# A change to a kernel

A Trainium2 kernel in raw Bass. Each change is traced through the code before it is run; then its result is given, and at the end why.

## The inputs

From the reference program:

~~~python
D_MODEL = 1024
BATCH = 1
SEQ = 1024
DEPTH = 1
DEC_BATCH = 8
DEC_SEQ = 8
PAST_LEN = 1024
PAGE_SIZE = 128
M_HEADS = 4
M_DK = 128
M_DV = 128
M_QK_WIDTH = M_HEADS * M_DK
M_WIDTH = M_HEADS * M_DV
MLSTM_CHUNK = 64
A_GROUPS = ((128, 1), (512, 4), (2048, 16))
A_HPG = 4
A_HD = 64
A_HEADS = len(A_GROUPS) * A_HPG
A_WIDTH = A_HEADS * A_HD
A_OUT_WIDTH = A_HPG * A_HD
A_BLOCK = 128
ROPE_THETA = 10000.0
D_FF = 2816
EPS = 1e-6
COL_SIZES = (M_QK_WIDTH, M_QK_WIDTH, M_WIDTH, M_HEADS, M_HEADS, M_WIDTH,
             A_WIDTH, A_WIDTH, A_WIDTH, D_MODEL, D_MODEL)
D_IN = sum(COL_SIZES)
kernel_name = "mlstm_dilated_swa_gated_macaron_step"
F32 = jnp.float32
_drawn_inputs = setup_inputs
def setup_inputs(seed: int = 0) -> dict:
    key = jax.random.key(seed)
    ks = jax.random.split(key, 32)
    def nrm(k, shape, scale):
        return jax.random.normal(k, shape, F32) * scale
    def gain(k, shape):
        return 1.0 + 0.02 * jax.random.normal(k, shape, F32)
    win_shape = lambda w: (DEPTH, DEC_BATCH, min(w, PAST_LEN), 2, A_HPG, A_HD)
    return {
        "x_prompt": nrm(ks[0], (BATCH, SEQ, D_MODEL), 1.0),
        "x_sample": nrm(ks[1], (DEC_BATCH, DEC_SEQ, D_MODEL), 1.0),
        "state_mlstm_C": nrm(ks[2], (DEPTH, DEC_BATCH, M_HEADS, M_DV, M_DK), 0.5),
        "state_mlstm_n": nrm(ks[3], (DEPTH, DEC_BATCH, M_HEADS, M_DK), 0.5),
        "state_mlstm_m": nrm(ks[4], (DEPTH, DEC_BATCH, M_HEADS), 1.0),
        "cache_win128_kv": nrm(ks[5], win_shape(A_GROUPS[0][0]), 1.0),
        "cache_win512_kv": nrm(ks[6], win_shape(A_GROUPS[1][0]), 1.0),
        "cache_win2048_kv": nrm(ks[7], win_shape(A_GROUPS[2][0]), 1.0),
        "g_ffn1": gain(ks[8], (DEPTH, D_MODEL)),
        "w1_gate": nrm(ks[9], (DEPTH, D_MODEL, D_FF), D_MODEL ** -0.5),
        "w1_up": nrm(ks[10], (DEPTH, D_MODEL, D_FF), D_MODEL ** -0.5),
        "w1_down": nrm(ks[11], (DEPTH, D_FF, D_MODEL), D_FF ** -0.5),
        "g_mix": gain(ks[12], (DEPTH, D_MODEL)),
        "w_in": nrm(ks[13], (DEPTH, D_MODEL, D_IN), D_MODEL ** -0.5),
        "b_igate": nrm(ks[14], (DEPTH, M_HEADS), 0.1),
        "b_fgate": 3.0 + 3.0 * jax.random.uniform(ks[15], (DEPTH, M_HEADS), F32),
        "g_mhead": gain(ks[16], (DEPTH, M_WIDTH)),
        "w_up_m": nrm(ks[17], (DEPTH, M_WIDTH, D_MODEL), M_WIDTH ** -0.5),
        "w_up_a": nrm(ks[18], (DEPTH, A_OUT_WIDTH, D_MODEL), A_OUT_WIDTH ** -0.5),
        "w_out": nrm(ks[19], (DEPTH, D_MODEL, D_MODEL), D_MODEL ** -0.5),
        "g_ffn2": gain(ks[20], (DEPTH, D_MODEL)),
        "w2_gate": nrm(ks[21], (DEPTH, D_MODEL, D_FF), D_MODEL ** -0.5),
        "w2_up": nrm(ks[22], (DEPTH, D_MODEL, D_FF), D_MODEL ** -0.5),
        "w2_down": nrm(ks[23], (DEPTH, D_FF, D_MODEL), D_FF ** -0.5),
        "g_final": gain(ks[24], (D_MODEL,)),
    }
def setup_inputs(seed=0):
    import zlib
    import numpy as np
    out = dict(_drawn_inputs(seed))
    spreads = {}
    factors = {'g_ffn1': 4.366,
     'g_mhead': 48.738,
     'g_ffn2': 7.614,
     'g_final': 8.134,
     'cache_win128_kv': 8.0,
     'cache_win512_kv': 8.0,
     'cache_win2048_kv': 8.0,
     'w_up_a': 4.216}
    for name, (base, spread) in spreads.items():
        noise = np.random.default_rng([zlib.crc32(name.encode()), seed]).standard_normal(out[name].shape)
        drawn = base * np.exp(spread * noise) if base else spread * noise
        out[name] = jnp.asarray(drawn.astype(out[name].dtype))
    for name, factor in factors.items():
        out[name] = (out[name] * factor).astype(out[name].dtype)
    return out
~~~

## The kernel

This version passes the check below. Parts that the changes do not touch are left out, as marked.

~~~python
from contextlib import ExitStack
import numpy as np
import concourse.bass as bass
from concourse import mybir
F32 = mybir.dt.float32
F32R = mybir.dt.float32r
BF16 = mybir.dt.bfloat16
ALU = mybir.AluOpType
ACT = mybir.ActivationFunctionType
AX = mybir.AxisListType
P = 128
D = 1024
KT = D // P
SEQ, NB, T = 1024, 8, 8
SAMP = NB * T
TOK = SEQ + SAMP
F = 2816
FFN_ITERS = F // (2 * P)
CHUNKS = ((0, 384), (384, 384), (768, TOK - 768))
NC = len(CHUNKS)
H = 4
DK = 128
HD = 64
# ... lines 24 to 35 left out
PU_F = 6 * FFN_ITERS
PU_UP = PU_F + 20 * NC
PU_FFN2 = PU_UP + KT * NC
AU_IF = 24 * FFN_ITERS
AU_V = AU_IF + NC
AU_OUT = AU_V + 5 * 9
AU_FFN2 = AU_OUT + KT * NC
# ... lines 43 to 48 stand in the diff
PAIRS_BEFORE = (0, PU_F, PU_FFN2, PU_FFN2 + 6 * FFN_ITERS)
C_ONES, C_ID, C_G, C_GM, C_EPS, C_ONE, C_BI, C_BF, C_MS, C_N = 0, 128, 256, 288, 292, 293, 294, 295, 296, 297
M_CAUSAL, M_SAMPLE, M_BLOCK, M_N = 0, 128, 192, 200
A_BAND, A_PAIR, A_ID, A_SAMP, A_N = 0, 256, 384, 512, 512 + 1176
SROW = H * T
KEYS_S = 128 + 512 + 512 + 24
SC_WIDTH = (152, 512, 512)
SC_KEY = (0, 152, 664)
# ... lines 57 to 63 left out
UNITS = attention_units()
NU = len(UNITS)
# ... lines 66 to 69 left out
def program(nc, stream, xT, cols, masks, amasks, cos_t, sin_t, state_in, m_in, kc_in, vc_in,
            y_out, c_out, m_out, cs_out, ms_out, kr_out, va_out):
    dram = lambda name, shape: nc.dram_tensor(name, shape, F32).ap()
    zqko = dram("zqko", (12, P, TOK))
    zgate = dram("zgate", (16, P, TOK))
    qr = dram("qr", (G, 2, P, TOK))
    x_kept = dram("x_kept", (P, KT, TOK))
# ... lines 77 to 79 left out
    rows = dram("rows", (3, H, TOK))
    mix = dram("mix", (6, P, TOK))
    o_att = dram("o_att", (SEQ, G, H, HD + 2))
    ctx = ExitStack()
    with ctx:
        at = [16512]
        def place(name, shape, dt=F32, offset=None):
            size = int(np.prod(shape[1:])) * (2 if dt == BF16 else 4)
            size = -(-size // 32) * 32
            o = at[0] if offset is None else offset
            t = nc.alloc_sbuf_tensor_at(name, shape, dt, offset=o)
            if offset is None:
                at[0] += size
            return t
        def overlay(base):
            o = [base]
            def put(name, shape, dt=F32):
                t = place(name, shape, dt, o[0])
                o[0] += -(-int(np.prod(shape[1:])) * (2 if dt == BF16 else 4) // 32) * 32
                assert o[0] <= 229344, (name, o[0])
                return t
            return put
# ... lines 102 to 113 left out
        TEMP = at[0]
        put = overlay(TEMP)
# ... lines 116 to 118 left out
        put = overlay(TEMP)
        stage = put("stage", [P, 2, 2, 384])
        svm = put("svm", [P, 2, 2, DK + 1])
# ... lines 122 to 128 stand in the diff
        sint = put("sint", [P, TOK])
# ... lines 130 to 132 left out
        gna = put("gna", [32, W32])
# ... lines 134 to 138 left out
        lrow = put("lrow", [1, 2, 32])
# ... lines 140 to 145 stand in the diff
            for t, name in ((qT, "qT"), (kT, "kT"), (nM, "nM"), (nm, "nm"), (Wd, "Wd"), (qw, "qw")):
                t.append(put(f"{name}{s}", [P, TOK]))
            v1.append(put(f"v1_{s}", [P, 9, DK + 1]))
            for t, name in ((hn, "hn"), (oT, "oT")):
                t.append(put(f"{name}{s}", [P, TOK]))
            Cs.append(put(f"Cs{s}", [P, NB, DK + 1]))
        ss = put("ss", [P, TOK])
        Cp = put("Cp", [P, 2, DK + 1])
        kw = put("kw", [P, 2, DK])
# ... lines 155 to 164 stand in the diff
        qn = put("qn", [P, SAMP])
        put = overlay(16512)
        aqk = put("aqk", [HD, 2, 2, H, SEQ])
        aq, ak = aqk[:, :, 0], aqk[:, :, 1]
        av = put("av", [P, 2, NBLK, H * (HD + 1)])
        ap_ = put("ap_", [P, 2, 512])
# ... lines 171 to 178 stand in the diff
        sqs = put("sqs", [P, G, 2, SAMP])
        sks = put("sks", [P, G, 2, SAMP])
        vnw = put("vnw", [G * T, NB, H * (HD + 1)])
# ... lines 182 to 185 left out
        put = overlay(16512)
# ... lines 187 to 195 left out
        oacc = put("oacc", [P, 2, H, HD + 1])
# ... lines 197 to 207 stand in the diff
        acc_free = sem("acc_free")
        acc_full = sem("acc_full")
        acthi_done = sem("acthi_done")
        amb_ready = sem("amb_ready")
        arg_ready = sem("arg_ready")
        as_full = sem("as_full")
        att_const = sem("att_const")
# ... lines 215 to 217 left out
        c_out_ = [sem(f"c_out_{i}") for i in range(2)]
# ... lines 219 to 225 left out
        exp_ready = sem("exp_ready")
        gM_ready = sem("gM_ready")
        gate_full = sem("gate_full")
# ... lines 229 to 235 left out
        head_done = sem("head_done")
# ... lines 237 to 243 stand in the diff
        hn_ready = sem("hn_ready")
        ht_ready = sem("ht_ready")
        idb_ready = sem("idb_ready")
        if_staged = sem("if_staged")
        if_stored = sem("if_stored")
        kw_ready = sem("kw_ready")
        mg_hid = sem("mg_hid")
        mg_ready = sem("mg_ready")
        mix_const = sem("mix_const")
# ... lines 253 to 256 left out
        mx_hid = sem("mx_hid")
        mx_in = [sem(f"mx_in{i}") for i in range(4)]
        mx_ready = sem("mx_ready")
# ... lines 260 to 266 left out
        p_ready = sem("p_ready")
        pair_free = sem("pair_free")
        pm_ready = sem("pm_ready")
        pt_full = sem("pt_full")
        pt_ready = sem("pt_ready")
# ... lines 272 to 274 left out
        rs_read = sem("rs_read")
# ... lines 276 to 288 left out
        soT_ready = sem("soT_ready")
# ... lines 290 to 298 left out
        ss_full = sem("ss_full")
        st_full = sem("st_full")
        std_ready = sem("std_ready")
        stored = [sem(f"stored{i}") for i in range(2)]
# ... lines 303 to 306 left out
        up_full = sem("up_full")
# ... lines 308 to 320 left out
        def _(sp):
# ... lines 322 to 347 left out
            def load_keys(g):
                s = g % 2
                for half in range(2):
                    for dst, src in ((aq, qr), (ak, kr_out)):
                        sp.dma_start(dst[32 * half:32 * half + 32, s],
                                     src[g, half, :, 0:SEQ].rearrange("(h p) t -> p h t", h=H)).then_inc(att_in[s], 16)
            sp.wait_ge(x_saved, 48)
            sp.wait_ge(h_ready, 48)
            sp.wait_ge(stored[0], 16 * 18)
            sp.wait_ge(stored[1], 16 * 18)
            load_keys(0)
            sp.wait_ge(up_full, PU_UP)
            sp.wait_ge(stored[0], 16 * 30)
            sp.wait_ge(stored[1], 16 * 30)
# ... lines 362 to 374 stand in the diff
                                 (kT[s][:], zqko[4 + h]), (qT[s][:], zqko[h]),
                                 (nm[s][:], rows[1, h].unsqueeze(0).to_broadcast([P, TOK])),
                                 (v1[s][:, 0:8], vm[0:SEQ, h].rearrange("(n p) e -> p n e", p=P)),
                                 (v1[s][0:SAMP, 8], vm[SEQ:TOK, h])):
# ... lines 379 to 383 left out
            def load_values(g):
                s = g % 2
                if g == 0:
                    sp.dma_start(av[:, s], va_out[0:SEQ, g].rearrange("(n p) e -> p n e", p=P)).then_inc(att_in[s], 16)
                elif g == 1:
                    v = va_out[0:SEQ, g].rearrange("(q p r) e -> r p q e", p=P, r=4)
                    for r in range(4):
                        sp.dma_start(av[:, s, 2 * r:2 * r + 2], v[r]).then_inc(att_in[s], 16)
# ... lines 392 to 398 stand in the diff
            load_values(1)
            load_head(1)
            load_late(1)
            last_of = [max(u for u, x_ in enumerate(UNITS) if x_[0] == g) for g in range(G)]
            def store_outputs(u):
                g, blk, h0, nh, nk = UNITS[u]
# ... lines 405 to 437 left out
            for w in range(9 * H):
# ... lines 439 to 451 left out
                if h > 0 and c == 6:
# ... lines 453 to 457 left out
                    else:
                        sp.wait_ge(cs_outd, 16 * h)
                        sp.dma_start(smk[:], amasks[0:SROW, A_SAMP:A_N]).then_inc(s_const, 16)
# ... lines 461 to 465 left out
            sp.dma_start(mix[H - 1], ss[:]).then_inc(hm_out, 16)
            sp.wait_ge(hm_out, 16 * H)
            sp.wait_ge(cs_outd, 16 * H)
# ... lines 469 to 474 stand in the diff
                    load_values_s(n)
# ... lines 476 to 478 left out
                if n >= 2:
                    sp.wait_ge(yT_ready, n - 1)
# ... lines 481 to 496 stand in the diff
            sp.wait_ge(soT_ready, NB)
            for h in range(H):
                sp.dma_start(mix[4 + h // 2, 64 * (h % 2):64 * (h % 2) + 64, SEQ:TOK],
                             soT[:, h].rearrange("d b t -> d (b t)")).then_inc(s_out, 16)
            sp.wait_ge(c_out_[0], 16 * 4)
            sp.wait_ge(c_out_[1], 16 * 4)
# ... lines 503 to 518 stand in the diff
                for j in range(3):
                    slab_behind(3 * i + j, j)
            for c in range(NC):
                a, w = CHUNKS[c]
# ... lines 523 to 540 left out
        def _(pe):
            ones = con[:, C_ONES:C_ONES + P]
            ident = con[:, C_ID:C_ID + P]
# ... lines 544 to 603 left out
            for s in range(5):
# ... lines 605 to 619 left out
                if s == 0:
                    for c, (a, w) in enumerate(CHUNKS):
                        v = if_unit(c)
                        pe.wait_ge(acc_free, v + 1)
                        products(bank(4 + v % 4, w), lambda k: (
                            whi[:, S_IF % 3, k * 256:k * 256 + P], wlo[:, S_IF % 3, k * 256:k * 256 + P],
                            h_hi[:, k, a:a + w], h_lo[:, k, a:a + w]), KT).then_inc(acc_full, 1)
            pe.wait_ge(std_ready, 6)
            with pe.Fori(0, 3) as i:
                for j in range(6):
                    pe.wait_ge(slab_ready, 6 * i + (S_F + j + 1))
                    for c in range(NC):
# ... lines 632 to 637 stand in the diff
                    pair_unit(j, c, PU_F + 54 + 3 * j + c, (3 * j + c) % 2)
                    if c == 0:
                        release(gate_full, PU_F + 54 + 3 * j + 1)
            release(up_full, PU_UP)
# ... lines 642 to 644 left out
            def scores(w):
# ... lines 646 to 649 left out
                if w == 0:
                    pe.wait_ge(pair_free, PU_UP + 2)
# ... lines 652 to 688 left out
            def states(w):
# ... lines 690 to 692 left out
                if c < 8:
# ... lines 694 to 696 left out
                    pe.matmul(ps[:, 3, 0:DK + 1], kw[:, w % 2, :], v1[s][:, c, :], start=True, stop=True).then_inc(cu_full, 1)
                else:
                    pe.wait_ge(cp_ready, 8 * h + 8)
                    for q in range(NB):
# ... lines 701 to 704 left out
                        pe.matmul(ps[:, 3 - q % 2, 0:DK + 1], kw[0:SAMP, w % 2, :], vex[:, q, :],
                                  start=True, stop=True).then_inc(su_full, 1)
# ... lines 707 to 716 stand in the diff
                if g == 1:
# ... lines 718 to 720 left out
            def att_scores(u):
                g, blk, h0, nh, nk = UNITS[u]
                s = g % 2
                if u == 0:
                    pe.wait_ge(amb_ready, 1)
                if u == 0 or UNITS[u - 1][0] != g:
                    pe.wait_ge(att_in[s], ATT_IN[g])
                if u >= 2:
                    pe.wait_ge(p_ready, u - 1)
# ... lines 730 to 744 left out
            def att_values(u):
                g, blk, h0, nh, nk = UNITS[u]
# ... lines 747 to 776 left out
            for c in range(NC):
                norm_head(H - 1, c)
            def s_scores(b):
# ... lines 780 to 786 stand in the diff
                pe.wait_ge(s_const, S_CONST)
                pe.wait_ge(s_in[b % 3], 16 * (b // 3 + 1))
                for i, wd in enumerate(SC_WIDTH):
# ... lines 790 to 799 left out
            def s_turn(b):
# ... lines 801 to 803 left out
                for i in range(9):
                    a = 0 if i == 0 else 152 + (i - 1) * P
# ... lines 806 to 811 stand in the diff
                    pe.wait_ge(so_ready, b)
# ... lines 813 to 815 left out
            def s_out_turn(b):
                pe.wait_ge(so_ready, b + 1)
                if b >= 1:
                    pe.wait_ge(soT_ready, b)
# ... lines 820 to 842 left out
            pe.wait_ge(soT_ready, NB)
            jm = [(S_UP + i) % 3 for i in range(3)]
            for c, (a, w) in enumerate(CHUNKS):
                pe.wait_ge(mx_ready, 6 * (c + 1))
                for d in range(KT):
                    unit = PU_UP + KT * c + d
                    par = d % 2
                    pe.wait_ge(pair_free, unit + 1)
                    for k0, nk, full, half in ((0, 4, gate_full, 0), (4, 2, up_full, 1)):
# ... lines 852 to 858 stand in the diff
                j = (S_OUT + s) % 3
                pe.wait_ge(slab_ready, S_OUT + s + 1)
                for c, (a, w) in enumerate(CHUNKS):
                    pe.wait_ge(pair_free, PU_UP + KT * (c + 1) + 2)
                    for dd in range(2):
                        v = AU_OUT + 6 * s + 2 * c + dd
                        pe.wait_ge(acc_free, v + 1)
                        products(bank(4 + v % 4, w), lambda k: (
                            whi[:, j, k * 256 + dd * P:k * 256 + (dd + 1) * P], wlo[:, j, k * 256 + dd * P:k * 256 + (dd + 1) * P],
                            h_hi[:, k, a:a + w], h_lo[:, k, a:a + w]), KT).then_inc(acc_full, 1)
# ... lines 869 to 875 left out
        def _(act):
            eps = con[:, C_EPS:C_EPS + 1]
# ... lines 878 to 908 left out
            def ffn(n):
                pu, fu = (0, 0) if n == 0 else (PU_FFN2, 6 * FFN_ITERS)
                with act.Fori(0, FFN_ITERS) as i:
                    for j in range(2):
                        for c, (a, w) in enumerate(CHUNKS):
                            k = 3 * j + c
                            par = k % 2
                            act.wait_ge(gate_full, 6 * i + (pu + k + 1))
                            act.activation(silu[:, par, 0:w], bank(2 * par, w), ACT.Silu).then_inc(silu_done, 1)
                            act.wait_ge(mul_done, 6 * i + (fu + k + 1))
                            act.activation(act_hi[:, j, a:a + w], bank(2 * par + 1, w), ACT.Copy).then_inc(acthi_done, 1)
# ... lines 920 to 924 left out
            norm(1, lambda c: act.wait_ge(acc_free, 4 + AU_IF - 16 + 8 * c))
# ... lines 926 to 931 stand in the diff
                    rws, tok = (slice(0, P), slice(t * P, (t + 1) * P)) if t < 8 else (slice(SAMP, P), slice(SEQ, TOK))
# ... lines 933 to 937 left out
                if s == 0:
                    for c, (a, w) in enumerate(CHUNKS):
                        act.wait_ge(if_staged, c + 1)
                        act.dma_start(zif[:, a:a + w], zif_s[:, c, 0:w]).then_inc(if_stored, 16)
# ... lines 942 to 949 left out
            def plain(u, kind, pair, c):
                a, w = CHUNKS[c]
                par = u % 2
                if u >= 2:
                    act.wait_ge(stored[par], 16 * (u // 2))
                for half, full in ((0, gate_full), (1, up_full)):
                    act.wait_ge(full, PU_F + u + 1)
                    ins = act.activation(stage[:, par, half, 0:w], bank(2 * par + half, w),
# ... lines 958 to 967 left out
            act.activation(gl[:], ge[:], ACT.Ln, bias=con[0:32, C_ONE:C_ONE + 1]).then_inc(gl_ready, 1)
# ... lines 969 to 972 left out
            act.dma_start(lastrow[0].unsqueeze(1), scan_b[:, 1, 191:192]).then_inc(grow_io, 16)
            act.dma_start(lastrow[1].unsqueeze(1), scan_g[:, 1, 191:192]).then_inc(grow_io, 16)
            act.wait_ge(grow_io, 32)
            act.dma_start(lrow[:], lastrow.unsqueeze(0)).then_inc(grow_io, 16)
            for j in range(6):
                for c, (a, w) in enumerate(CHUNKS):
                    u = 18 + 3 * j + c
                    act.wait_ge(rope_ready, 3 * j + c + 1)
# ... lines 981 to 991 stand in the diff
                    r = slice(8 * h, 8 * h + 8)
# ... lines 993 to 1025 stand in the diff
                if c < 8:
                    act.activation(kw[:, w % 2, :], ps[:, 0, 0:P], ACT.Copy,
                                   scale=ecol[:, h % 2, 2, c:c + 1]).then_inc(kw_ready, 1)
                else:
                    act.activation(kw[0:SAMP, w % 2, :], ps[0:SAMP, 0, 0:P], ACT.Copy).then_inc(kw_ready, 1)
            def head_squares(h):
# ... lines 1032 to 1034 left out
                act.activation(ss[:], hn[h % 2][:], ACT.Square).then_inc(sqh_ready, 1)
# ... lines 1036 to 1042 stand in the diff
            def att_exps(u):
                g, blk, h0, nh, nk = UNITS[u]
# ... lines 1045 to 1048 left out
                for i in range(nh):
                    ins = act.activation(ap_[:, u % 2, i * wd:(i + 1) * wd], ps[:, 4 + u % 2, i * wd:(i + 1) * wd], ACT.Exp,
                                         bias=amx[:, u % 4, i:i + 1])
                ins.then_inc(p_ready, 1)
            def att_copy(u):
# ... lines 1054 to 1056 left out
                act.activation(apt[:, u % 2, :], ps[:, 6, :], ACT.Copy).then_inc(pt_ready, 1)
# ... lines 1058 to 1063 stand in the diff
                    keys(w + 1)
                if w < NU:
                    att_copy(w)
                if w + 1 < NU:
# ... lines 1068 to 1073 left out
                    exps(h + 1)
# ... lines 1075 to 1080 stand in the diff
                    act.wait_ge(st_full, b - 1)
                for i, wd in enumerate(SC_WIDTH):
                    ins = act.activation(spx[:, b % 2, SC_KEY[i]:SC_KEY[i] + wd], ps[0:SROW, i, 0:wd], ACT.Exp,
                                         bias=smx[:, b % 2, 3:4])
# ... lines 1085 to 1101 stand in the diff
            act.wait_ge(ms_stored, 16)
        @block.vector
        def _(dve):
            steps = [0]
            def link(ins):
                steps[0] += 1
                ins.then_inc(dve_step, 1)
                dve.wait_ge(dve_step, steps[0])
            dve.sem_inc(acc_free, 4)
            dve.sem_inc(pair_free, 2)
# ... lines 1112 to 1114 left out
            def norm(n, x_done):
                gains = con[:, C_G + 8 * n:C_G + 8 * n + 8]
                def scaled(c, k):
# ... lines 1118 to 1129 left out
                    ins = dve.scalar_tensor_tensor(htmp[:, q % 2, 0:w], x[:, k, a:a + w], gains[:, k:k + 1],
# ... lines 1131 to 1147 left out
            def ffn(n, norm_step):
# ... lines 1149 to 1155 left out
                def activations(i):
                    for j in range(2):
                        for c, (a, w) in enumerate(CHUNKS):
                            k = 3 * j + c
                            par = k % 2
# ... lines 1161 to 1237 left out
            for j in range(6):
                for c, (a, w) in enumerate(CHUNKS):
# ... lines 1240 to 1242 left out
                    A, B = bank(2 * par, w), bank(2 * par + 1, w)
# ... lines 1244 to 1255 left out
            for c in range(NBLK):
                link(dve.tensor_tensor(mtmp[:, c, :], mrow[:, :, c], lr[:, 1, :, c], ALU.max))
                ins = dve.tensor_tensor(mrow[:, :, c + 1], mtmp[:, c, :], lr[:, 0, :, c], ALU.add)
# ... lines 1259 to 1267 left out
            def args(h):
                s = h % 2
                dve.wait_ge(head_in[s], HEAD_IN * (h // 2 + 1))
                blocks = lambda t: t[:, 0:SEQ].rearrange("p (c t) -> p c t", t=P)
                samples = lambda t: t[:, SEQ:TOK].rearrange("p (b t) -> p b t", t=T)
                nMp, nMs = blocks(nM[s][:]), samples(nM[s][:])
                for c in range(NBLK):
                    dve.scalar_tensor_tensor(Wd[s][:, c * P:(c + 1) * P], nMp[:, c, :], gcol[:, c, h:h + 1],
                                             msk[:, M_CAUSAL:M_CAUSAL + P], ALU.add, ALU.add)
                dve.scalar_tensor_tensor(Wd[s][0:SAMP, SEQ:TOK], nM[s][0:SAMP, SEQ:TOK], gcol[0:SAMP, 8, h:h + 1],
                                         msk[0:SAMP, M_SAMPLE:M_SAMPLE + SAMP], ALU.add, ALU.add)
                dve.tensor_tensor(blocks(qw[s][:]), nMp, mpb[:, h, :].unsqueeze(2).to_broadcast([P, 8, P]), ALU.add)
                dve.tensor_tensor(samples(qw[s][:]), nMs, msb[:, h, :].unsqueeze(2).to_broadcast([P, 8, T]), ALU.add)
                dve.tensor_tensor(ecol[:, s, 0, :], mpb[:, h, :], nMp[:, :, P - 1], ALU.add)
                dve.tensor_tensor(ecol[:, s, 1, :], msb[:, h, :], nMs[:, :, T - 1], ALU.add)
                dve.tensor_tensor(ecol[:, s, 2, :], gcol[:, 0:8, h], nMp[:, :, P - 1], ALU.add)
                link(dve.tensor_tensor(own[:, s, :], nMs[0:SAMP, :, T - 1], msk[0:SAMP, M_BLOCK:M_BLOCK + NB], ALU.mult))
                link(dve.tensor_reduce(wsc[:, s, 0:1], own[:, s, :], AX.X, ALU.add))
                dve.tensor_tensor(wsc[:, s, 1:2], wsc[:, s, 0:1], gcol[0:SAMP, 8, h:h + 1], ALU.add).then_inc(arg_ready, 1)
            def queries(h):
                s = h % 2
                dve.wait_ge(exp_ready, h + 1)
                dve.tensor_tensor(qw[s][:], qT[s][:], qw[s][:], ALU.mult).then_inc(qw_ready, 1)
            def sample_parts(h):
# ... lines 1292 to 1298 left out
                for b in range(NB):
                    ins = dve.tensor_scalar(vex[:, b, :], v1[s][0:SAMP, 8, :], own[:, s, b:b + 1], None, ALU.mult)
                ins.then_inc(samp_ready, 1)
            def weights(w):
                h, c = divmod(w, 9)
# ... lines 1304 to 1310 stand in the diff
                                  ALU.mult).then_inc(pm_ready, 1)
# ... lines 1312 to 1345 left out
            def finish(h):
                dve.wait_ge(rs_ready, h + 1)
                link(dve.scalar_tensor_tensor(ss[:], hn[h % 2][:], con[:, C_GM + h:C_GM + h + 1], ss[:], ALU.mult, ALU.mult))
                dve.tensor_tensor(ss[:], ss[:], oT[h % 2][:], ALU.mult).then_inc(head_done, 1)
            def att_max(u):
                nh = UNITS[u][3]
                dve.wait_ge(as_full, u + 1)
                if u >= 4:
                    dve.wait_ge(o_ready, u - 3)
                dve.tensor_reduce(amx[:, u % 4, 0:nh], ps[:, 4 + u % 2, :].rearrange("p (h k) -> p h k", h=nh), AX.X, ALU.max,
                                  negate=True).then_inc(mx_full, 1)
            def att_out(u):
                nh = UNITS[u][3]
                dve.wait_ge(ov_full, u + 1)
                if u >= 2:
# ... lines 1361 to 1374 stand in the diff
                    weights(w + 1)
                if w + 1 < NU:
                    att_max(w + 1)
# ... lines 1378 to 1382 left out
                if c == 8:
                    sample_states(h)
                    if h + 1 < H:
                        queries(h + 1)
                if w < NU:
                    att_out(w)
                if c == 4 and h > 0:
# ... lines 1390 to 1396 stand in the diff
            for r in range(2):
                for p in range(2):
                    h, rw = 2 * p + r, slice(64 * r, 64 * r + 64)
# ... lines 1400 to 1405 stand in the diff
                for i, wd in enumerate(SC_WIDTH):
# ... lines 1407 to 1448 left out
            def c_out(n):
                s = n % 2
                dve.wait_ge(yt_full, n + 1)
                if n >= 2:
                    dve.wait_ge(c_out_[s], 16 * (n // 2))
# ... lines 1454 to 1456 left out
            for b in range(NB):
# ... lines 1458 to 1461 left out
                if b + 1 < NB:
                    group_weights(b + 1)
                    s_max(b + 1)
                if b > 0:
# ... lines 1466 to 1483 stand in the diff
                    dve.wait_ge(sg_in[n % 2], 16 * (n // 2 + 1))
                    dve.wait_ge(gate_full, PU_UP + n + 1)
# ... lines 1486 to 1488 left out
                    dve.wait_ge(up_full, PU_UP + n + 1)
                    dve.tensor_tensor(B, B, sgate[:, n % 2, 1, 0:w], ALU.mult).then_inc(sg_read, 1)
                    dve.wait_ge(sg_read, n + 1)
                    dve.tensor_tensor(B, B, mgt[:, 0:w], ALU.add).then_inc(mg_ready, 1)
# ... lines 1493 to 1500 stand in the diff
                        d = 2 * s + dd
                        dve.wait_ge(acc_full, v + 1)
                        dve.tensor_tensor(x[:, d, a:a + w], bank(4 + v % 4, w), x[:, d, a:a + w], ALU.add).then_inc(acc_free, 1)
# ... lines 1504 to 1507 left out
def constants():
    ident = np.eye(P, dtype=np.float32)
    t = np.arange(P)
    masks = np.zeros((P, M_N), np.float32)
# ... lines 1512 to 1529 left out
    half = HD // 2
# ... lines 1531 to 1534 left out
def kernel(x_prompt, x_sample, state_mlstm_C, state_mlstm_n, state_mlstm_m,
# ... lines 1536 to 1540 left out
    A = np.asarray
    f32 = np.float32
    ident, masks, am, cos_t, sin_t = constants()
# ... lines 1544 to 1587 left out
    m_in = np.ascontiguousarray(A(state_mlstm_m)[0].T)
# ... lines 1589 to 1597 left out
    ins = dict(stream=stream, xT=xT, cols=cols, masks=masks, amasks=am, cos_t=cos_t, sin_t=sin_t,
               state_in=state_in, m_in=m_in, kc_in=kc_in, vc_in=vc_in)
# ... lines 1600 to 1602 left out
    ins = {k: np.ascontiguousarray(v) for k, v in ins.items()}
    args = [nc.dram_tensor(k, v.shape, F32, kind="ExternalInput").ap() for k, v in ins.items()]
# ... lines 1605 to 1619 left out
~~~

## The check

Each version is built for the chip and then run in the instruction-level simulator with its race detector on. The run must end, and the outputs must be finite and agree with the reference within bounds. A version can fail by a data race, a semaphore race, a deadlock, NaN or inf, wrong values, a read of memory that it has not written, or a refusal by the build. The simulator fills memory that was never written with NaN and refuses most reads of bytes that still belong to an earlier tile.

## Change 1, to the kernel above

~~~diff
--- before.py
+++ after.py
@@ -43,6 +43,8 @@
 AU_END = AU_FFN2 + 24 * FFN_ITERS
 def v_unit(s, t):
     return AU_IF + 9 * s + t + (NC if s else 0)
+def sums_bank(h, c):
+    return 0 if h < H - 1 else 4 + c
 def if_unit(c):
     return AU_IF + 9 + c
 SUM_BANK = (0, 2, 3)
@@ -122,7 +124,14 @@
         sva = put("sva", [P, 2, H, HD + 1])
         at[0] = TEMP + 10496
         silu = place("silu", [P, 2, 384])
-        zif_s = place("zif_s", [8, NC, 384], F32, at[0] - 3072)
+        zif_s = place("zif_s", [8, NC, 384], F32, TEMP)
+        assert at[0] <= 229344
+        at[0] = TEMP + 10496 + 3072
+        msk = place("msk", [P, M_N])
+        gcol = place("gcol", [P, 9, H])
+        mpb = place("mpb", [P, H, 8])
+        msb = place("msb", [P, H, NB])
+        amb = place("amb", [P, 384], BF16)
         assert at[0] <= 229344
         put = overlay(ACTS)
         cost = put("cost", [P, TOK])
@@ -140,6 +149,7 @@
         mrow = put("mrow", [1, H, NBLK + 1])
         mtmp = put("mtmp", [1, NBLK, H])
         mcol = put("mcol", [32, 1])
+        amf = put("amf", [P, 384])
         put = overlay(MIX)
         qT, kT, nM, nm, v1, Wd, qw, hn, oT, Cs = ([] for _ in range(10))
         for s in range(2):
@@ -155,10 +165,6 @@
         Pm = put("Pm", [P, 2, P])
         vex = put("vex", [SAMP, NB, DK + 1])
         den = put("den", [P, P])
-        msk = put("msk", [P, M_N])
-        gcol = put("gcol", [P, 9, H])
-        mpb = put("mpb", [P, H, 8])
-        msb = put("msb", [P, H, NB])
         ecol = put("ecol", [P, 2, 3, 8])
         own = put("own", [SAMP, 2, 8])
         wsc = put("wsc", [SAMP, 2, 2])
@@ -171,8 +177,6 @@
         apt = put("apt", [P, 2, 512])
         ao = put("ao", [P, 2, H, HD + 2])
         amx = put("amx", [P, 4, 4])
-        amf = put("amf", [P, A_SAMP])
-        amb = put("amb", [P, 384], BF16)
         put = overlay(MIX)
         kc = [put("kc0", [P, 2, 1152])]
         vc = [put("vc0", [P, 9, H * (HD + 1)])]
@@ -197,11 +201,14 @@
         yat = put("yat", [P, 2, H * HD])
         yT = put("yT", [P, 2, 2, P])
         put = overlay(ACTS)
-        mx_hi = put("mx_hi", [P, 6, 384], F32R)
-        mx_lo = put("mx_lo", [P, 6, 384], F32R)
+        mx_hi = [put("mx_hi0", [P, 6, 384], F32R)]
+        mx_lo = [put("mx_lo0", [P, 6, 384], F32R)]
         mxin = put("mxin", [P, 4, 384])
         sgate = put("sgate", [P, 2, 2, 384])
         mgt = put("mgt", [P, 384])
+        put = overlay(16512)
+        mx_hi.append(put("mx_hi1", [P, 6, 384], F32R))
+        mx_lo.append(put("mx_lo1", [P, 6, 384], F32R))
         ps = nc.alloc_psum_tensor("ps", [P, 8, 512], F32)
         bank = lambda b, w: ps[:, b, 0:w]
         sem = lambda name: ctx.enter_context(nc.semaphore(name))
@@ -237,7 +244,11 @@
         head_in = [sem(f"head_in{i}") for i in range(2)]
         late_in = [sem(f"late_in{i}") for i in range(2)]
         x_saved = sem("x_saved")
+        gt_full = sem("gt_full")
+        gcol_ready = sem("gcol_ready")
+        wd_ready = sem("wd_ready")
         x_back = sem("x_back")
+        x_back2 = sem("x_back2")
         hhi_ready = sem("hhi_ready")
         hi_split = sem("hi_split")
         hm_out = sem("hm_out")
@@ -362,13 +373,8 @@
             sp.wait_ge(v_stored[0], 16 * 23)
             sp.wait_ge(v_stored[1], 16 * 22)
             sp.wait_ge(grows_out, 16 * (1 + 24))
-            sp.dma_start(msk[:], masks).then_inc(mix_const, 16)
-            for h in range(H):
-                sp.dma_start(gcol[:, 0:8, h], rows[2, h, 0:SEQ].rearrange("(n p) -> p n", p=P),
-                             allow_slow_non_contiguous=True).then_inc(mix_const, 16)
+            sp.wait_ge(amb_ready, 1)
             sp.dma_start(gcol[0:SAMP, 8, :], rows[2, :, SEQ:TOK].rearrange("h p -> p h"), allow_slow_non_contiguous=True).then_inc(mix_const, 16)
-            sp.dma_start(mpb[:], m_out[:, 0:8].unsqueeze(0).to_broadcast([P, H, 8])).then_inc(mix_const, 16)
-            sp.dma_start(msb[:], m_in.unsqueeze(0).to_broadcast([P, H, NB])).then_inc(mix_const, 16)
             def load_head(h):
                 s = h % 2
                 for dst, src in ((nM[s][:], rows[0, h].unsqueeze(0).to_broadcast([P, TOK])),
@@ -392,7 +398,6 @@
                 else:
                     sp.dma_start(av[:, s], va_out[0:SEQ, g].rearrange("(i u) e -> i u e", u=8)).then_inc(att_in[s], 16)
             load_head(0)
-            sp.dma_start(amf[:], amasks[:, 0:A_SAMP]).then_inc(att_const, 16)
             load_values(0)
             load_late(0)
             load_keys(1)
@@ -469,6 +474,12 @@
             sp.wait_ge(cp_out, 16 * H)
             for s in range(2):
                 sp.wait_ge(o_stored[s], 16 * len(UNITS[s::2]))
+            def load_branch(c, k):
+                a, w = CHUNKS[c]
+                n = 6 * c + k
+                if n >= 4:
+                    sp.wait_ge(mx_ready, n - 3)
+                sp.dma_start(mxin[:, n % 4, 0:w], mix[k, :, a:a + w]).then_inc(mx_in[n % 4], 16)
             for n in range(NB):
                 if n > 0:
                     load_keys_s(n)
@@ -481,16 +492,13 @@
                     sp.dma_start(mix[4:6, :, (n - 2) * P:(n - 1) * P].rearrange("j p t -> p j t"),
                                  yT[:, n % 2]).then_inc(c_out_[n % 2], 16)
                     slab_behind(S_UP + n - 2, (S_UP + n - 2) % 3)
-            def load_branches(c):
-                a, w = CHUNKS[c]
-                for k in range(6):
-                    n = 6 * c + k
-                    if n >= 4:
-                        sp.wait_ge(mx_ready, n - 3)
-                    sp.dma_start(mxin[:, n % 4, 0:w], mix[k, :, a:a + w]).then_inc(mx_in[n % 4], 16)
-            sp.wait_ge(c_out_[0], 16 * 3)
-            sp.wait_ge(c_out_[1], 16 * 3)
-            load_branches(0)
+                if n == 5:
+                    sp.wait_ge(c_out_[0], 16 * 2)
+                    sp.wait_ge(c_out_[1], 16 * 2)
+                    for k in range(4):
+                        load_branch(0, k)
+            load_branch(0, 4)
+            load_branch(0, 5)
             for n in range(NBLK - 2, NBLK):
                 sp.wait_ge(yT_ready, n + 1)
                 sp.dma_start(mix[4:6, :, n * P:(n + 1) * P].rearrange("j p t -> p j t"), yT[:, n % 2]).then_inc(c_out_[n % 2], 16)
@@ -503,16 +511,18 @@
             sp.wait_ge(s_out, 16 * H)
             for c in range(NC):
                 a, w = CHUNKS[c]
-                if c > 0:
-                    load_branches(c)
                 for d in range(KT):
                     n = KT * c + d
                     if n >= 2:
                         sp.wait_ge(sg_read, n - 1)
                     sp.dma_start(sgate[:, n % 2, :, 0:w],
                                  zgate.rearrange("(j d) p t -> d p j t", j=2)[d, :, :, a:a + w]).then_inc(sg_in[n % 2], 16)
-                    if n == 2:
-                        sp.dma_start(x[:], x_kept).then_inc(x_back, 16)
+                    if c + 1 < NC and d >= 2:
+                        load_branch(c + 1, d - 2)
+                    if n == KT * 2 + 2:
+                        sp.wait_ge(up_full, PU_UP + KT * 2)
+                        sp.dma_start(x[:, 0:2], x_kept[:, 0:2]).then_inc(x_back, 16)
+                        sp.dma_start(x[:, 2:KT], x_kept[:, 2:KT]).then_inc(x_back2, 16)
             for s in range(S_UP + 6, 3 * (-(-(S_UP + 6) // 3))):
                 slab_behind(s, s % 3)
             with sp.Fori(-(-(S_UP + 6) // 3), SLABS // 3) as i:
@@ -632,6 +642,8 @@
                         pair_unit(j % 3, c, 18 * i + (PU_F + 3 * j + c), (3 * j + c) % 2)
                         if c == 0:
                             release(gate_full, 18 * i + (PU_F + 3 * j + 1))
+            pe.wait_ge(gM_ready, 1)
+            pe.transpose(ps[:, 4, 0:32], gna[:, 0:P], ident[0:32, 0:32]).then_inc(gt_full, 1)
             for j in range(2):
                 pe.wait_ge(slab_ready, S_F + 18 + j + 1)
                 for c in range(NC):
@@ -707,10 +719,12 @@
             def norm_head(h, c):
                 a, w = CHUNKS[c]
                 pe.wait_ge(sqh_ready, h + 1)
-                pe.wait_ge(kw_ready, min(9 * (h + 1) + c + 3, 9 * H))
-                if h == H - 1 and c > 0:
-                    pe.wait_ge(rs_read, 3 * h + c)
-                pe.matmul(bank(0, w), ones, ss[:, a:a + w], start=True, stop=True).then_inc(ss_full, 1)
+                if h < H - 1:
+                    pe.wait_ge(kw_ready, 9 * (h + 1) + c + 3)
+                else:
+                    pe.wait_ge(p_ready, NU)
+                    pe.wait_ge(pt_ready, NU)
+                pe.matmul(bank(sums_bank(h, c), w), ones, ss[:, a:a + w], start=True, stop=True).then_inc(ss_full, 1)
             def tokens(t, g, blk, n=1):
                 if g == 0:
                     return t[:, blk * P:(blk + n) * P]
@@ -780,7 +794,7 @@
                 if b == 0:
                     pe.wait_ge(sqb_ready, 1)
                     pe.wait_ge(o_ready, NU)
-                    pe.wait_ge(rs_read, 3 * H)
+                    pe.wait_ge(kw_ready, 9 * H)
                     pe.wait_ge(cs_ready, NB * H)
                 else:
                     pe.wait_ge(sp_ready, b)
@@ -806,6 +820,8 @@
                     pe.transpose(ps[:, 3, i * SROW:(i + 1) * SROW], spx[:, b % 2, a:a + P], ident[0:SROW, 0:SROW])
                 pe.transpose(ps[0:G * T, 3, 9 * SROW:10 * SROW], spx[:, b % 2, 128:152], ident[0:SROW, 0:SROW]).then_inc(st_full, 1)
             def s_values(b):
+                if b == 0:
+                    pe.wait_ge(rs_read, 3 * H)
                 pe.wait_ge(spt_ready, b + 1)
                 pe.wait_ge(sv_in[b % 2], 16 * (b // 2 + 1))
                 if b >= 1:
@@ -852,7 +868,7 @@
                         products(bank(2 * par + half, w), lambda k: (
                             whi[:, jm[(k0 + k) // 2], (k % 2) * D + d * P:(k % 2) * D + (d + 1) * P],
                             wlo[:, jm[(k0 + k) // 2], (k % 2) * D + d * P:(k % 2) * D + (d + 1) * P],
-                            mx_hi[:, k0 + k, 0:w], mx_lo[:, k0 + k, 0:w]), nk).then_inc(full, 1)
+                            mx_hi[c % 2][:, k0 + k, 0:w], mx_lo[c % 2][:, k0 + k, 0:w]), nk).then_inc(full, 1)
             pe.wait_ge(up_full, PU_FFN2)
             pe.sem_inc(slab_free, 3)
             for s in range(4):
@@ -926,6 +942,9 @@
             act.wait_ge(acc_free, 4 + AU_IF)
             act.dma_start(cost[:], cos_t).then_inc(tab_in, 16)
             act.dma_start(sint[:], sin_t).then_inc(tab_in, 16)
+            act.dma_start(msk[:], masks).then_inc(mix_const, 16)
+            act.dma_start(msb[:], m_in.unsqueeze(0).to_broadcast([P, H, NB])).then_inc(mix_const, 16)
+            act.dma_start(amf[:], amasks[:, 0:384]).then_inc(att_const, 16)
             for s in range(5):
                 for t in range(9):
                     n = 9 * s + t
@@ -981,11 +1000,28 @@
                     act.sem_inc(pair_free, 1)
                     dst = (qr if j < 3 else kr_out)[j % 3]
                     store(u, dst[:, :, a:a + w].rearrange("s p t -> p s t"))
+            def gate_unit(i, j, c):
+                a, w = CHUNKS[c]
+                k = 3 * j + c
+                par = k % 2
+                act.wait_ge(stored[par], 48 * i + 16 * (18 + k // 2))
+                for half, full in ((0, gate_full), (1, up_full)):
+                    act.wait_ge(full, 6 * i + (PU_F + 36 + k + 1))
+                    ins = act.activation(stage[:, par, half, 0:w], bank(2 * par + half, w), ACT.Sigmoid)
+                ins.then_inc(pair_free, 1)
+                act.wait_ge(pair_free, 6 * i + (2 + PU_F + 36 + k + 1))
+                act.dma_start(zgate.rearrange("(i j s) p t -> i j p s t", j=2, s=2)[i, j, :, :, a:a + w],
+                              stage[:, par, :, 0:w]).then_inc(stored[par], 16)
+            gate_unit(0, 0, 0)
             act.wait_ge(mrow_ready, 1)
             act.dma_start(m_out.unsqueeze(0), mrow[:]).then_inc(grows_out, 16)
+            gate_unit(0, 0, 1)
             act.wait_ge(grows_out, 16)
             for h in range(H):
                 act.dma_start(mcol[8 * h:8 * h + 8, :], m_out[h, 0:8].unsqueeze(1)).then_inc(grow_io, 16)
+            act.dma_start(mpb[:], m_out[:, 0:8].unsqueeze(0).to_broadcast([P, H, 8])).then_inc(mix_const, 16)
+            gate_unit(0, 0, 2)
+            gate_unit(0, 1, 0)
             act.wait_ge(gM_ready, 1)
             for n, t in enumerate((ge, gl, gna)):
                 for h in range(H):
@@ -993,33 +1029,30 @@
                     act.dma_start(rows[n, h, 0:SEQ].rearrange("(c t) -> c t", t=P), t[r, 0:P]).then_inc(grows_out, 16)
                     act.dma_start(rows[n, h, SEQ:TOK].rearrange("(b t) -> b t", t=T), t[r, P:W32]).then_inc(grows_out, 16)
             act.dma_start(ms_out, gmn[:, P + T - 1:P + T]).then_inc(ms_stored, 16)
-            with act.Fori(0, 4) as i:
+            gate_unit(0, 1, 1)
+            gate_unit(0, 1, 2)
+            with act.Fori(1, 4) as i:
                 for j in range(2):
-                    for c, (a, w) in enumerate(CHUNKS):
-                        k = 3 * j + c
-                        par = k % 2
-                        act.wait_ge(stored[par], 48 * i + 16 * (18 + k // 2))
-                        for half, full in ((0, gate_full), (1, up_full)):
-                            act.wait_ge(full, 6 * i + (PU_F + 36 + k + 1))
-                            ins = act.activation(stage[:, par, half, 0:w], bank(2 * par + half, w), ACT.Sigmoid)
-                        ins.then_inc(pair_free, 1)
-                        act.wait_ge(pair_free, 6 * i + (2 + PU_F + 36 + k + 1))
-                        act.dma_start(zgate.rearrange("(i j s) p t -> i j p s t", j=2, s=2)[i, j, :, :, a:a + w],
-                                      stage[:, par, :, 0:w]).then_inc(stored[par], 16)
+                    for c in range(NC):
+                        gate_unit(i, j, c)
             def exps(h):
                 s = h % 2
                 act.wait_ge(arg_ready, h + 1)
+                act.activation(ecol[:, s], ecol[:, s], ACT.Exp)
                 act.activation(Wd[s][:, 0:SEQ], Wd[s][:, 0:SEQ], ACT.Exp)
-                act.activation(Wd[s][0:SAMP, SEQ:TOK], Wd[s][0:SAMP, SEQ:TOK], ACT.Exp)
-                act.activation(qw[s][:], qw[s][:], ACT.Exp)
-                act.activation(ecol[:, s], ecol[:, s], ACT.Exp)
+                act.activation(Wd[s][0:SAMP, SEQ:TOK], Wd[s][0:SAMP, SEQ:TOK], ACT.Exp).then_inc(wd_ready, 1)
+                if h > 0:
+                    late_exps(h)
+            def late_exps(h):
+                s = h % 2
+                act.activation(nm[s][:], nm[s][:], ACT.Exp)
                 act.activation(wsc[:, s, 1:2], wsc[:, s, 1:2], ACT.Exp)
-                act.activation(nm[s][:], nm[s][:], ACT.Exp).then_inc(exp_ready, 1)
+                act.activation(qw[s][:], qw[s][:], ACT.Exp).then_inc(exp_ready, 1)
             def keys(w):
                 h, c = divmod(w, 9)
                 act.wait_ge(ts_full, w + 1)
                 if c == 0:
-                    act.wait_ge(exp_ready, h + 1)
+                    act.wait_ge(wd_ready, h + 1)
                 if w >= 2:
                     act.wait_ge(cu_full, 8 * ((w - 2) // 9) + min((w - 2) % 9 + 1, 8))
                     act.wait_ge(su_full, 8 * ((w - 1) // 9))
@@ -1036,7 +1069,7 @@
             def head_scale(h, c):
                 a, w = CHUNKS[c]
                 act.wait_ge(ss_full, 3 * h + c + 1)
-                act.activation(ss[:, a:a + w], bank(0, w), ACT.Ln, bias=eps, scale=1.0 / DK).then_inc(rs_read, 1)
+                act.activation(ss[:, a:a + w], bank(sums_bank(h, c), w), ACT.Ln, bias=eps, scale=1.0 / DK).then_inc(rs_read, 1)
                 if c == 2:
                     act.wait_ge(rs_read, 3 * h + 3)
                     act.activation(ss[:], ss[:], ACT.Exp, scale=-0.5).then_inc(rs_ready, 1)
@@ -1058,6 +1091,7 @@
             exps(0)
             keys(0)
             att_exps(0)
+            late_exps(0)
             for w in range(9 * H):
                 h, c = divmod(w, 9)
                 if w + 1 < 9 * H:
@@ -1075,6 +1109,11 @@
             head_squares(H - 1)
             for c in range(NC):
                 head_scale(H - 1, c)
+            def branch_high(c, k):
+                n = 6 * c + k
+                w = CHUNKS[c][1]
+                act.wait_ge(mx_in[n % 4], 16 * (n // 4 + 1))
+                act.activation(mx_hi[c % 2][:, k, 0:w], mxin[:, n % 4, 0:w], ACT.Copy).then_inc(mx_hid, 1)
             for b in range(NB):
                 act.wait_ge(smx_ready, b + 1)
                 if b >= 2:
@@ -1085,17 +1124,18 @@
                 ins.then_inc(sp_ready, 1)
                 act.wait_ge(ocw_ready, b + 1)
                 act.activation(ocw[:, b % 2], ocw[:, b % 2], ACT.Exp).then_inc(oce_ready, 1)
+            for k in range(6):
+                branch_high(0, k)
+            act.wait_ge(soT_ready, NB)
+            act.wait_ge(c_out_[0], 16 * 4)
+            act.wait_ge(c_out_[1], 16 * 4)
             for c, (a, w) in enumerate(CHUNKS):
-                if c > 0:
-                    act.wait_ge(up_full, PU_UP + KT * c)
-                for k in range(6):
-                    n = 6 * c + k
-                    act.wait_ge(mx_in[n % 4], 16 * (n // 4 + 1))
-                    act.activation(mx_hi[:, k, 0:w], mxin[:, n % 4, 0:w], ACT.Copy).then_inc(mx_hid, 1)
                 for d in range(KT):
                     n = KT * c + d
                     act.wait_ge(mg_ready, n + 1)
                     act.activation(h_hi[:, d, a:a + w], bank(2 * (d % 2) + 1, w), ACT.Copy).then_inc(mg_hid, 1)
+                    if c + 1 < NC and d >= 2:
+                        branch_high(c + 1, d - 2)
             norm(2, lambda c: act.wait_ge(acc_free, 4 + AU_OUT + 18 + 2 * (c + 1)))
             ffn(1)
             norm(3, lambda c: act.wait_ge(acc_free, 4 + AU_END - 16 + 8 * c))
@@ -1304,7 +1344,7 @@
                 n = P if c < 8 else SAMP
                 dve.wait_ge(ts_full, w + 1)
                 if c == 0:
-                    dve.wait_ge(exp_ready, h + 1)
+                    dve.wait_ge(wd_ready, h + 1)
                 if w >= 2:
                     dve.wait_ge(nd_full, w - 1)
                 dve.tensor_tensor(Pm[0:n, w % 2, 0:n], ps[0:n, 1, 0:n], Wd[h % 2][0:n, c * P:c * P + n],
@@ -1361,14 +1401,18 @@
                     dve.wait_ge(o_stored[u % 2], 16 * (u // 2))
                 dve.tensor_copy(ao[:, u % 2, 0:nh, 0:HD + 1], ps[:, 7, 0:nh * (HD + 1)].rearrange("p (h e) -> p h e", h=nh))
                 dve.tensor_copy(ao[:, u % 2, 0:nh, HD + 1], amx[:, u % 4, 0:nh]).then_inc(o_ready, 1)
-            dve.wait_ge(mix_const, 16 * 8)
-            args(0)
-            queries(0)
+            dve.wait_ge(gt_full, 1)
+            dve.tensor_copy(gcol[:, 0:8, :].rearrange("p c h -> p h c"),
+                            ps[:, 4, 0:32].rearrange("p (h c) -> p h c", h=H)).then_inc(gcol_ready, 1)
+            dve.wait_ge(gcol_ready, 1)
             dve.wait_ge(att_const, 16)
             dve.wait_ge(idb_ready, 1)
-            dve.tensor_copy(amb[:], amf[:, 0:384]).then_inc(amb_ready, 1)
+            dve.tensor_copy(amb[:], amf[:]).then_inc(amb_ready, 1)
+            dve.wait_ge(mix_const, 16 * 4)
+            args(0)
+            att_max(0)
             weights(0)
-            att_max(0)
+            queries(0)
             for w in range(9 * H):
                 h, c = divmod(w, 9)
                 if w + 1 < 9 * H:
@@ -1390,7 +1434,6 @@
                     finish(h - 1)
                 if c == 5 and h + 1 < H:
                     args(h + 1)
-            finish(H - 1)
             dve.wait_ge(s_const, S_CONST)
             dve.tensor_copy(smb[:], smk[:])
             link(dve.memset(sqb[:], 0.0))
@@ -1400,6 +1443,7 @@
                     ins = dve.tensor_copy(sqb[rw, :, p, :, T * h:T * h + T],
                                           sqs[rw, :, p, :].rearrange("d g (b t) -> d g b t", t=T))
             ins.then_inc(sqb_ready, 1)
+            finish(H - 1)
             def s_max(b):
                 s = b % 2
                 dve.wait_ge(ss2_full, b + 1)
@@ -1466,18 +1510,16 @@
                     s_out(b - 1)
                 c_out(b)
             s_outputs(NB - 1)
-            def branch_lows(c):
-                a, w = CHUNKS[c]
-                for k in range(6):
-                    n = 6 * c + k
-                    dve.wait_ge(mx_hid, n + 1)
-                    dve.tensor_tensor(mx_lo[:, k, 0:w], mxin[:, n % 4, 0:w], mx_hi[:, k, 0:w].bitcast(F32),
-                                      ALU.subtract).then_inc(mx_ready, 1)
-            branch_lows(0)
+            def branch_low(c, k):
+                n = 6 * c + k
+                w = CHUNKS[c][1]
+                dve.wait_ge(mx_hid, n + 1)
+                dve.tensor_tensor(mx_lo[c % 2][:, k, 0:w], mxin[:, n % 4, 0:w], mx_hi[c % 2][:, k, 0:w].bitcast(F32),
+                                  ALU.subtract).then_inc(mx_ready, 1)
+            for k in range(6):
+                branch_low(0, k)
             s_out(NB - 1)
             for c, (a, w) in enumerate(CHUNKS):
-                if c > 0:
-                    branch_lows(c)
                 for d in range(KT):
                     n = KT * c + d
                     A, B = bank(2 * (d % 2), w), bank(2 * (d % 2) + 1, w)
@@ -1493,8 +1535,10 @@
                     dve.wait_ge(mg_hid, n + 1)
                     dve.tensor_tensor(h_lo[:, d, a:a + w], B, h_hi[:, d, a:a + w].bitcast(F32),
                                       ALU.subtract).then_inc(pair_free, 1)
-            dve.wait_ge(x_back, 16)
+                    if c + 1 < NC and d >= 2:
+                        branch_low(c + 1, d - 2)
             for s in range(4):
+                dve.wait_ge(x_back2 if s else x_back, 16)
                 for c, (a, w) in enumerate(CHUNKS):
                     for dd in range(2):
                         v = AU_OUT + 6 * s + 2 * c + dd
~~~

### Trace

1. The diff, hunk by hunk.
 - `sums_bank`: bank 0 for heads 0 to 2, banks 4, 5, 6 for head 3.
 - `zif_s` moves to `TEMP`. `msk`, `gcol`, `mpb`, `msb`, `amb` move behind `silu`. `amf` shrinks to 384 columns and moves into the ACTS overlay.
 - `mx_hi`/`mx_lo` become pairs, the second at 16512.
 - New semaphores are `gt_full`, `gcol_ready`, `wd_ready`, `x_back2`.
 - SP drops the constant loads, waits `amb_ready`, loads branch chunk 0 partly at n == 5 and later chunks inside the gate loop, and reloads x in two parts at n == 18.
 - PE gains a transpose of `gna` to bank 4, new waits in `norm_head`, `s_scores`, `s_values`, and `mx_hi[c % 2]`.
 - ACT issues the constant DMAs, unrolls gate iteration 0, and splits `exps`.
 - DVE copies `gcol` from PSUM, reorders its prologue, delays `finish(H - 1)`, and interleaves `branch_low`.

2. Space. `silu` is 3072 bytes, so the block starts at TEMP+13568. 800 + 160 + 128 + 128 + 768 = 1984 bytes, ending at TEMP+15552. The value of `TEMP` is left out, so the total cannot be formed; an assert guards it. `MIX` and `ACTS` are left out too, so their overlap with this block cannot be computed.

3. `zif_s` now lies on `stage`: 4608 bytes inside `stage`'s 6144, clear of `svm` at TEMP+6144. Can `plain(0)` write `stage` while the DMA still reads `zif_s`? The stores are issued in the s == 0 pass and count `if_stored`; `plain` comes after all five passes. The wait on `if_stored` is in left-out lines. Nothing printed shows a race, and the gate rows must be reloaded from `zif` somewhere, so this stays a residual risk.

4. Constant counts. `mix_const`: `msk`, `msb`, `mpb` on ACT and `gcol[0:SAMP, 8, :]` on SP give 64, equal to `dve.wait_ge(mix_const, 16 * 4)`. `att_const`: one DMA, 16. `mpb` reads `m_out` after `act.wait_ge(grows_out, 16)`, which covers its store.

5. `gcol`. Rows of `gna` are 8h + c by `r = slice(8 * h, 8 * h + 8)`. The transpose gives column 8h + c, and `"p (h c) -> p h c"` matches. ACT stores `gna` after `gM_ready`, so it is complete there. `gna` has 32 partitions and the identity is 32 by 32; the output is fp32 in PSUM. Bank 4 last held accumulators of the V units: DVE's V copies precede the DVE instruction that posts `gM_ready`. The next writer is `att_scores(0)`, behind `amb_ready`, which follows `gcol_ready`. Closed.

6. Does PE's wait on `gM_ready` make a cycle? The loop covers units 0 to 53; gate units are 36 to 59. ACT takes unit 36, waits `mrow_ready`, takes 37, then 38 and 39, then waits `gM_ready`. PE can stall there on `pair_free`, but the path to `gM_ready` runs through DVE and the small DMAs, with no visible PE dependency. Afterwards ACT takes 40, 41 and the rest. `stored` stays 18 + 3 per iteration: i = 3, k = 5 waits 144 + 320 = 464, 29 stores, correct; the total per parity is 30. No cycle.

7. SP waits `amb_ready`; DVE reaches it before `mix_const`, so the SP load that completes `mix_const` is not required first. `load_head(0)` now follows the last reads of `gna` and `amf`, which protects an overlap of MIX with ACTS.

8. Prologue. ACT: `exps(0)` posts `wd_ready`, then `keys(0)`, `att_exps(0)`, `late_exps(0)`. DVE: `args(0)`, `att_max(0)`, `weights(0)`, `queries(0)`. `att_max(0)` needs `att_scores(0)`, which needs `amb_ready` and the loaded keys and values. `queries(0)` needs `late_exps(0)`, which needs `att_max(0)`. A cycle would need PE to do a product needing `qw_ready` before `att_scores(0)`; PE's prologue is left out. DVE's loop runs `weights(w + 1)` and `att_max(w + 1)` ahead of turn w, which fits scores issued first.
 `ecol` is written before the ACTIVATE that posts `wd_ready`. The Trainium skill's PSUM page says ScalarE's queue is strict FIFO, and `keys` and `weights` wait for that increment. `nm`, `wsc`, `qw` precede or carry `exp_ready`, and `queries` waits for it.

9. Head 3 norms. Banks 4 and 5 were read by `att_max`, then by ACT's exponentials (`p_ready` NU); bank 6 by `att_copy` (`pt_ready` NU). Both are waited. Three distinct banks mean PE never writes a bank ACT is reading, which is the collision the Trainium skill's PSUM page warns of; the columns of `ss` are also disjoint. `h < H - 1` waits at most 9·3 + 2 + 3 = 32, below 36.

10. `s_scores(0)` writes banks 0 to 2. Bank 0's last reader is `keys`, covered by `kw_ready` 36; DVE readers by `sqb_ready`, `o_ready` and `cs_ready`. `s_turn` uses bank 3. `s_values(0)` waits `rs_read` 12 before reusing later banks. The `yat` products need DVE past `finish(H - 1)`, hence past the `ss` sums.

11. `finish(H - 1)` after `s_const`: does SP need `head_done` 4 before the constant loads? The `smk` load stands in the h > 0, c == 6 branch, waiting `cs_outd` 16·h, ahead of `mix[H - 1]`. The other loads in `S_CONST` are in left-out lines. `sqs` to `vnw` sit about 18.6 to 30 KB into MIX, in slot 0, freed by head 2, so loading before `head_done` 4 is consistent. No printed cycle.

12. Early branches. At n = 5 blocks 0 to 3 are issued; `c_out_` 32 each means all four landed, covering columns 0 to 383. `load_branch(0, 4)` waits `mx_ready` 1, which DVE posts after its b loop. That loop's b = 7 needs `c_out_[1]` 48, block 5, stored by SP at n = 7 before the stall. ACT's `branch_high` for the first four branches follows its own loop, independent of the stall. No deadlock. `mxin` is filled earlier than before; whether a sample buffer shares those bytes is left out.

13. Later chunks. At c = 0, d = 2 SP loads n = 6 after `mx_ready` 3; ACT and DVE consume it at the same d. At d = 7, n = 11 needs `mx_ready` 8, posted at d = 3. Chunk 2 rewrites `mx_hi[0]` after ACT has seen `mg_ready` 11, so chunk 0 products are done. `mx_hi[1]` at 16512 is first written after `mx_in` for n = 6, issued after the `s_out` and both `c_out_` waits, so the sample overlay there is dead.

14. x reload. At n = 18 SP waits `up_full` PU_UP + 16: every product reading `mx_hi[1]` and `mx_lo[1]` is complete, since matmuls complete in order. Rows 0 and 1 count `x_back`, the rest `x_back2`; DVE's s = 0 uses d = 0, 1 only, and s ≥ 1 waits `x_back2`. Closed.

15. Weighing. Every printed count and order closes. The riskiest new access is the write of the second `mx` pair over x and the sample overlay, closed by `s_out`, `c_out_` and `up_full, PU_UP + KT * 2`. The residual risks are left-out addresses, `if_stored`, and PE's prologue order. A pass is forecast.

Verdict before the run: it passes the check (chance of passing: 72 in 100).

### Result

The version passed the check.

## Why change 1 passed

A near version failed with a data race:

~~~text
RaceCondition: Single-core race (core 0)
WRITE(Cs1_106) without proper synchronization with prior op READ(amf_86) which is DVE instruction #716, but this WRITE is only synchronized with DVE instructions through #714. The current op is SDMA packets on HWDGE queue of SP (qSPDynamicHW) engines 0,1,2,3,4,5,6,7,8,9,10,11,12,13,14,15 (#94 on engine 0).
Prior Instruction I-10815 : DVE TensorCopy wait:S[idb_ready]>=1 out=[dt.bfloat16@amb_71_set:[[384, 128], [1, 384]]] in=[dt.float32@amf_86_set:[[384, 128], [1, 384]]]  update:S[amb_ready]++1
[cut]
~~~

From that version to this one:

~~~diff
--- before.py
+++ after.py
@@ -374,4 +374,5 @@
             sp.wait_ge(v_stored[1], 16 * 22)
             sp.wait_ge(grows_out, 16 * (1 + 24))
+            sp.wait_ge(amb_ready, 1)
             sp.dma_start(gcol[0:SAMP, 8, :], rows[2, :, SEQ:TOK].rearrange("h p -> p h"), allow_slow_non_contiguous=True).then_inc(mix_const, 16)
             def load_head(h):
~~~

The place most easily broken is `amf`. The change moves it from the attention overlay into the ACTS overlay, whose bytes the head buffers of MIX later reuse. DVE reads it in `dve.tensor_copy(amb[:], amf[:]).then_inc(amb_ready, 1)`; SP then fills the head buffers by DMA.

In the passing version SP runs `sp.wait_ge(amb_ready, 1)` before `load_head` is called at all, so every head load is issued after that copy has completed. The rule comes from the message: a write must be synchronized with the earlier read of the same bytes.

The near version lacks only that line. Its message names the pair: the read of `amf_86` by DVE instruction #716, the TensorCopy with `update:S[amb_ready]++1`, and the write of `Cs1_106` by SDMA packets on SP's queue. That write was synchronized with DVE only through #714. SP's other waits there, such as `grows_out`, concern earlier work and do not cover this copy.

The wait makes no cycle: DVE's path to `amb_ready` needs `gt_full`, `att_const` and `idb_ready`; the `mix_const` wait, which SP's later `gcol` load helps meet, comes after it.

On a chip. No chip run of this version is shown, and a pass in the simulator leaves that open.

The trace in hindsight. Step 7 decided it: it gave the `amb_ready` wait as protection for an overlap of MIX with `amf`, and showed that the wait does not need the later SP load that completes `mix_const`. The message confirms that overlap for `Cs1`, which step 2 could not compute.

Step 8 is too narrow: `att_max(0)` now precedes `weights(0)` as well, so a PE wait on `pm_ready` before `att_scores(0)` would also close a cycle, not only one on `qw_ready`. The recount agrees: 1984 bytes, 64 for `mix_const`, 464 and 29 stores, 32 below 36, n = 11 needing `mx_ready` 8.

Steps 2, 3, 8, 11 and 12 rested on left-out addresses or lines. The pass settles, for the simulator, `zif_s` over `stage`, PE's prologue order, the `S_CONST` loads and the early `mxin` fill. Step 15 ranked the second `mx` pair riskiest; the near version's run points to `amf` instead.

To carry over. When a staging buffer moves into an overlay whose bytes a DMA later refills, check that the issuing queue waits on the completion of the buffer's last read, and that this read does not itself wait on a load behind that wait.
